# A change to a kernel

A Trainium2 kernel in raw Bass. Each change is traced through the code before it is run; then its result is given, and at the end why.

## The inputs

From the reference program:

~~~python
D_MODEL = 1024
BATCH = 1
SEQ = 256
DEPTH = 1
D_MIX = D_MODEL
D_A = D_MIX // 2
D_B = D_MIX - D_A
HEAD_CH = 64
N_HEADS_A = D_A // HEAD_CH
N_HEADS_B = D_B // HEAD_CH
CONV_A_WIDTH = 3
CONV_B_WIDTH = 31
D_IN = 3 * D_A + 2 * D_B
N_GROUPS = 4
EXPERTS_PER_GROUP = 8
N_EXPERTS = N_GROUPS * EXPERTS_PER_GROUP
TOP_K_IN_GROUP = 2
D_EXPERT = D_MODEL // 2
EPS = 1e-6
DEPTH_2 = 2
CHUNK = 64
HEAD_DIM = 64
H_A = 8
LEFT_CHUNKS = 8
REL_MAX = 256
H_B = 4
H_C = 8
H_IDX = 4
D_IDX = 64
TOPK_MAX = 256
H_X = 4
MEM_LEN = 256
D_FF = -(-8 * D_MODEL // (3 * 256)) * 256
QB = 128
ROPE_THETA = 10000.0
W_A = H_A * HEAD_DIM
W_B = H_B * 2 * HEAD_DIM
W_C = H_C * HEAD_DIM
IN_SPLITS = (W_A, W_A, W_A, W_B, W_B, W_B, W_C, W_C, W_C, H_IDX * D_IDX, D_IDX, H_IDX, 3 * D_MODEL)
N_IN = 3 * W_A + 3 * W_B + 3 * W_C + H_IDX * D_IDX + D_IDX + H_IDX + 3 * D_MODEL
REL_TABLE = CHUNK + REL_MAX
_drawn_inputs = setup_inputs
def setup_inputs(seed=0):
    out = dict(first_inputs(seed))
    for name, value in second_inputs(seed + 1).items():
        if name != "x":
            out[name + "_2"] = value
    return out
def setup_inputs(seed=0):
    import zlib
    import numpy as np
    out = dict(_drawn_inputs(seed))
    spreads = {}
    factors = {'b_route_group': 8.0, 'b_route_expert': 3.048, 'norm_cross_2': 6.014, 'mem_norm_2': 4.153}
    for name, (base, spread) in spreads.items():
        noise = np.random.default_rng([zlib.crc32(name.encode()), seed]).standard_normal(out[name].shape)
        drawn = base * np.exp(spread * noise) if base else spread * noise
        out[name] = __import__('jax').numpy.asarray(drawn.astype(out[name].dtype))
    for name, factor in factors.items():
        out[name] = (out[name] * factor).astype(out[name].dtype)
    return out
~~~

## The kernel

This version passes the check below. Parts that the changes do not touch are left out, as marked.

~~~python
from contextlib import ExitStack
import numpy as np
import concourse.bass as bass
from concourse import mybir
F32 = mybir.dt.float32
F32R = mybir.dt.float32r
I32 = mybir.dt.int32
ALU = mybir.AluOpType
ACT = mybir.ActivationFunctionType
AX = mybir.AxisListType
P = 128
SEQ = 256
D = 1024
KD = D // P
TT = SEQ // P
HALF = 512
D_A = 512
CH = 64
TAPS_A, TAPS_B = 3, 31
PAD_A, PAD_B = 1, 15
EPS = 1e-6
N_GROUPS, PER_GROUP = 4, 8
N_EXPERTS = N_GROUPS * PER_GROUP
PAIRS = N_EXPERTS // 2
D_EXPERT = 512
SLOTS = 64
MAX_PASSES = SEQ // SLOTS
LAYERS = 2
CHUNK = 64
REL = 320
REL_ROW = CHUNK + REL
TOPK = min(256, SEQ // 4)
D_FF = 2816
KF = D_FF // P
SCALE = float(CH) ** -0.5
NEG = -1.0e30
LAYER_LINKS = 124
TAKEN = -3.0e38
RING = 6
RAW = 3
PARTS = 4
PIECE = 4096
DUOS = 4
DUO = 1024
CONST = {}
# ... lines 46 to 51 left out
N_CONST = _at
# ... lines 53 to 68 left out
MIX_PIECES = [("w_in", c) for c in (3, 4, 0, 2, 1)] + [("w_out", 0), ("w_out", 1)]
MIX_SLOTS = [0, 1, 2, 3, 4, 5, 4]
Q_A, K_A, V_A, Q_B, K_B, V_B, Q_C, K_C, V_C = (("in", 512 * i, 512) for i in range(9))
IDX = ("in", 4608, 324)
GATES = [("in", 4932 + 512 * i, 512) for i in range(6)]
DOWN = [(0, 3), (3, 6), (6, 9), (9, 12), (12, 15), (15, 18), (18, 22)]
LAYER_PIECES = ([Q_A, K_A, V_A, Q_B, K_B, V_B, IDX] + GATES[:2] + [Q_C, K_C, V_C] + GATES[2:]
                + [("up", b) for b in range(3)] + [("out", 0), ("out", 1), ("kv_x",), ("q_x",), ("o_x",)]
                + [("gu", i) for i in range(KF // 2)] + [("down", i) for i in range(len(DOWN))])
N_MIX, N_LAYER = len(MIX_PIECES), len(LAYER_PIECES)
assert N_LAYER % RAW == 0
def is_split(piece):
    return piece[0] in ("out", "gu", "down") or (piece[0] == "in" and piece[2] == HALF)
def chunks_of(piece):
    if not is_split(piece):
        return 0
    return DOWN[piece[1]][1] - DOWN[piece[1]][0] if piece[0] == "down" else 4
SPLIT_THROUGH = [sum(chunks_of(p) for p in LAYER_PIECES[:i + 1]) for i in range(N_LAYER)]
DIRECT_THROUGH = [sum(not is_split(p) for p in LAYER_PIECES[:i + 1]) for i in range(N_LAYER)]
N_CHUNKS, N_DIRECT = SPLIT_THROUGH[-1], DIRECT_THROUGH[-1]
LAST_CHUNKS = N_CHUNKS - SPLIT_THROUGH[N_LAYER - RAW - 1]
LOADS = [2 if p[0] == "gu" else 1 for p in LAYER_PIECES]
EARLY = (["x0", "x1", "n_mix"] + [f"win{i}" for i in range(5)] + ["mem0", "mem1", "n_mem"]
         + ["ln_mean", "ln_var", "heads0", "heads1", "wout0", "wout1", "n_ffn", "tok0", "tok1", "logits", "rank"])
LATE = ["n_final"]
LAST = ["n_last", "out0", "out1"]
UNITS = ([("A", c, t) for c in range(4) for t in range(TT)] + [("B", c, t) for c in range(4) for t in range(TT)]
         + [("C", c, t) for c in range(4) for t in range(TT)] + [("X", c, t) for c in range(2) for t in range(TT)])
N_UNITS = len(UNITS)
ROPES = ["qb", "kb", "idx", "qc", "kc"]
# ... lines 99 to 111 left out
def gate_parts(starts, piece, gate):
    return {s + o: [("gates", piece + i, gate + i, o)] for i, s in enumerate(starts) for o in range(4)}
WORK = ([("norm", "mix"), ("lam",), ("proj", 0, "qa"), ("proj", 1, "ka"), ("proj_v", 2, "va"),
# ... lines 115 to 173 left out
WORK_SPLIT = with_splits(WORK)
POOL_CHUNKS = range(SPLIT_THROUGH[8], SPLIT_THROUGH[11])
def low_parts(n, on_pool):
    return sum((j in POOL_CHUNKS) == on_pool for j in range(n + 1))
NORM_OF = {0: "mix", 19: None, 24: "ffn"}
# ... lines 179 to 184 left out
        elif kind in ("proj", "proj_v"):
# ... lines 186 to 213 left out
def seat(names, before, at):
    units = others = 0
    for name in names:
        assert name not in at, name
        if name.startswith("u_"):
            d, units = units % 3, units + 1
        elif name.startswith("g_"):
            d = 3
        else:
            d, others = others % DUOS, others + 1
        at[name] = (d, before[d])
        before[d] += 1
def build(nc, x, mem, cst, vec1, vec2, relpad, w_in, w_out, w1, w3, w2, w_in_2, w_up_a, w_up_b, w_up_c,
# ... lines 227 to 235 left out
    with ExitStack() as ctx:
        def sb(name, shape, dt=F32):
            return ctx.enter_context(nc.sbuf_tensor(name, shape, dt))
        def sem(name):
            return ctx.enter_context(nc.semaphore(name))
        psum = ctx.enter_context(nc.psum_tensor("psum", [P, DUOS, DUO], F32))
        with ExitStack() as first_block:
            ring = first_block.enter_context(nc.sbuf_tensor("ring", [P, RING, PIECE], F32))
# ... lines 244 to 258 left out
        with ExitStack() as feed_forward:
            act_parts = feed_forward.enter_context(nc.sbuf_tensor("act_parts", [P, 2, 24, SEQ], F32R))
        act_hi, act_lo = act_parts[:, 0], act_parts[:, 1]
        big = sb("big", [P, 24 * SEQ])
        qk = sb("qk", [P, 16 * SEQ])
        vals = sb("vals", [P, 2, TT, HALF])
        outs = sb("outs", [P, 3, 4, SEQ])
# ... lines 266 to 277 left out
        def c(name):
            a, b = CONST[name]
            return consts[:, a:b]
        def g1(name):
            a, b = VEC1[name]
            return v1[:, a:b]
        def g2(name):
            a, b = VEC2[name]
            return v2[:, a:b]
        ident = c("ident")
# ... lines 288 to 292 left out
        tok_mix, tok_cross, tok_last = rtok[:, 4:6], rtok[:, 6:8], rtok[:, 8:10]
        def view(t, at, *dims):
            n = int(np.prod(dims))
            ap = t[:, at:at + n]
            if len(dims) == 2:
                return ap.rearrange("p (a b) -> p a b", a=dims[0])
            if len(dims) == 3:
                return ap.rearrange("p (a b c) -> p a b c", a=dims[0], b=dims[1])
            return ap
# ... lines 302 to 308 left out
        yT = view(big, 0, KD, SEQ)
        mem_std = score[:]
        root_heads = view(big, 4096, KD, SEQ)
        htok = view(big, 0, TT, D)
        sel = view(big, 2048, TT, 2, SLOTS)
        selw = view(big, 2048 + 256, TT, 2, SLOTS)
        xs = view(big, 2048 + 512, KD, P)
        selwT = view(big, 2048 + 512 + 1024, SEQ)
        silu1 = view(big, 3840 + 256, D_EXPERT)
        hid = view(big, 3840 + 768, D_EXPERT)
        hidT = view(big, 3840 + 1280, 4, P)
        ysb = view(qk, 0, D)
        gates = view(big, 0, 24, SEQ)
        heads = {n: view(qk, 4 * SEQ * i, 4, SEQ) for i, n in enumerate(("qa", "ka", "qb", "kb"))}
# ... lines 323 to 333 left out
        def small(*dims):
            n = int(np.prod(dims))
            at = used[0]
            used[0] += n
            assert used[0] <= 1024
            return view(route, at, *dims) if len(dims) > 1 else route[:, at:at + n]
        G, E = N_GROUPS, PER_GROUP
# ... lines 341 to 353 left out
        rank = small(TT, N_EXPERTS)
# ... lines 355 to 360 left out
        (ident_in, up_half, consts_in, mem_in, squares_a, x_in, vec2_in, turned, sq_ready, sums_done, std_ready, h_ready, x_ready,
         dve_chain, pad_ready, conv_a_ready, yb_raw, centred, silu_b, y_ready,
         logits_done, gexp_ready, gneg_ready, d12_ready, e12_ready, member_ready, ranks_done, passes_ready,
         sel_ready, gathered, xs_ready, selwT_ready, w1_done, w3_done, silu1_ready, hid_ready, hidT_done, hidT_ready,
         w2_done, ysb_ready, scat_done, scat_added, moe_chain,
         lam_dot, lam_exp, rot_done, cos_ready, rope_ready, idx_raw, idx_done, relu_ready, selneg_ready,
         scores_done, rowmax_ready, exp_ready, probs_ready, probsT_done, probsT_ready, attn_done, subln_ready,
# ... lines 368 to 370 left out
         act_ready, tanh_in) = (sem(n) for n in (
            "ident_in up_half consts_in mem_in squares_a x_in vec2_in turned sq_ready sums_done std_ready h_ready x_ready "
            "dve_chain pad_ready conv_a_ready yb_raw centred silu_b y_ready "
            "logits_done gexp_ready gneg_ready d12_ready e12_ready member_ready ranks_done passes_ready "
            "sel_ready gathered xs_ready selwT_ready w1_done w3_done silu1_ready hid_ready hidT_done hidT_ready "
            "w2_done ysb_ready scat_done scat_added moe_chain "
            "lam_dot lam_exp rot_done cos_ready rope_ready idx_raw idx_done relu_ready selneg_ready "
            "scores_done rowmax_ready exp_ready probs_ready probsT_done probsT_ready attn_done subln_ready "
# ... lines 379 to 382 left out
        def duo(name):
            return psum[:, seats[name][0], :]
        def enter(eng, name, l=0):
            d, n = seats[name]
            eng.wait_ge(duo_free[d], l * layer_tenancies[d] + n + 1)
        def freed(eng, name, l=0):
            d, n = seats[name]
            eng.wait_ge(duo_free[d], l * layer_tenancies[d] + n + 2)
        def free_of(name):
            return duo_free[seats[name][0]]
        def slot_of(i):
            return ring[:, MIX_SLOTS[i], :]
        def done_piece(eng, i):
            eng.wait_ge(piece_done, i + 1)
        def arrived(eng, i):
            eng.wait_ge(ring_full[MIX_SLOTS[i]], MIX_SLOTS[:i + 1].count(MIX_SLOTS[i]) * 16)
        def raw_of(i):
            return raw[:, i % RAW, :]
        def raw_arrived(eng, i, l):
            so_far = sum(LOADS[j] for j in range(i % RAW, i + 1, RAW))
            a_layer = sum(LOADS[j] for j in range(i % RAW, N_LAYER, RAW))
            eng.wait_ge(raw_full[i % RAW], (l * a_layer + so_far) * 16)
        def product_done(eng, i, l):
            if is_split(LAYER_PIECES[i]):
                eng.wait_ge(chunk_used, l * N_CHUNKS + SPLIT_THROUGH[i] + PARTS)
            else:
                eng.wait_ge(direct_done, l * N_DIRECT + DIRECT_THROUGH[i])
        def parts_ready(eng, n, l, before=0):
            if n in POOL_CHUNKS:
                eng.wait_ge(w_lo_pool_ready, l * len(POOL_CHUNKS) + low_parts(n, True))
            else:
                eng.wait_ge(w_lo_ready, (l - before) * (N_CHUNKS - len(POOL_CHUNKS)) + low_parts(n, False) + LAST_CHUNKS)
        def low_part(eng, n, l):
            eng.wait_ge(w_hi_ready, l * N_CHUNKS + n + 1)
            if eng is nc.gpsimd:
                eng.sem_inc(held, 1)
            return eng.tensor_tensor(chunk_part(w_lo, n), chunk_raw(n), chunk_part(w_hi, n).bitcast(F32), ALU.subtract)
        def raw_free(eng, i, l):
            before = (i - RAW) % N_LAYER
            if is_split(LAYER_PIECES[before]):
                parts_ready(eng, SPLIT_THROUGH[before] - 1, l, int(i < RAW))
            else:
                assert i >= RAW
                eng.wait_ge(direct_done, l * N_DIRECT + DIRECT_THROUGH[before])
        def chunk_source(n):
            i = next(j for j in range(N_LAYER) if SPLIT_THROUGH[j] > n)
            return i, n - (SPLIT_THROUGH[i] - chunks_of(LAYER_PIECES[i]))
        def chunk_raw(n):
            i, o = chunk_source(n)
            if LAYER_PIECES[i][0] == "down":
                return view(raw_of(i), o * D, KD, P)
            whole = view(raw_of(i), 0, KD, HALF)
            return whole[:, 2 * o:2 * o + 2, :] if is_values(i) else whole[:, :, o * P:(o + 1) * P]
        def is_values(i):
            return LAYER_PIECES[i] in (V_A, V_B, V_C)
        def buffer_user(n):
            if n >= PARTS:
                return n - PARTS
            return next(j for j in range(N_CHUNKS - PARTS, N_CHUNKS) if j % PARTS == n) - N_CHUNKS
        def chunk_part(parts, n):
            i, _ = chunk_source(n)
            dims = (2, HALF) if is_values(i) else (KD, P)
            return view(parts[:, n % PARTS, :], 0, *dims)
        def linker(eng, chain, per=0, index=0):
            linked = [0]
            def link(ins):
                linked[0] += 1
                ins.then_inc(chain, 1)
                eng.wait_ge(chain, index * per + linked[0])
            return link, linked
        def moe_ap(w):
            return w.rearrange("l e (k p) n -> (l e) p k n", p=P)
        w1_v, w3_v, w2_v = moe_ap(w1), moe_ap(w3), moe_ap(w2)
        def expert_cols(ap, q):
            return ap[:, :, bass.ds(q * 2, 2)].unsqueeze(3).broadcast_to([P, TT, 2, SLOTS])
        def unit_aps(u):
            kind, cc, qt = UNITS[u]
            nk = SEQ if kind == "X" else P * (qt + 1)
            if kind == "X":
                q, k = qx, kx
            else:
                q, k = {"A": (heads["qa"], heads["ka"]), "B": (heads["qb"], heads["kb"]),
                        "C": (heads["qc"], heads["kc"])}[kind]
            return kind, cc, qt, nk, q, k
        block = ctx.enter_context(nc.Block())
        @block.sync
        def _(sp):
            sp.dma_start(ident, cst[:, 0:P]).then_inc(ident_in, 16)
            sp.dma_start(xtok, x.rearrange("b (t p) d -> p (b t) d", p=P)).then_inc(x_in, 16)
            sp.dma_start(consts[:, P:N_CONST], cst[:, P:N_CONST]).then_inc(consts_in, 16)
# ... lines 473 to 484 left out
            def load_pair(q, n):
                for at, done, src, k, last in ((0, w1_done, w1_v, KD, 1), (2, w3_done, w3_v, KD, 3),
                                               (4, w2_done, w2_v, 4, N_MIX - 1)):
                    if n is None:
                        done_piece(sp, last)
                    else:
                        sp.wait_ge(done, n + 1)
                    for e in range(2):
                        sp.dma_start(view(ring[:, at + e, :], 0, k, PIECE // k),
                                     src[bass.ds(q * 2 + e, 1)].rearrange("a p k n -> (a p) k n")
                                     ).then_inc(moe_full[at + e], 16)
            load_pair(0, None)
            with sp.Fori(1, PAIRS) as q:
# ... lines 498 to 519 left out
                    def rows(w, k):
                        return w[bass.ds(l, 1)].rearrange("a (k p) n -> (a p) k n", p=P)
# ... lines 522 to 550 left out
        def _(pe):
            mm = pe.matmul
            def transpose_tokens(names, src):
                for half, name in enumerate(names):
                    enter(pe, name)
                    to = view(duo(name), 0, 4, SEQ)
                    for k in range(4):
                        for t in range(TT):
                            kk = half * 4 + k
                            last = pe.transpose(to[:, k, t * P:(t + 1) * P], src[:, t, kk * P:(kk + 1) * P], ident)
                    last.then_inc(turned, 1)
            def sums(name, mean, source, chunks, l=0):
                enter(pe, name, l)
                for k in range(chunks):
                    last = mm(duo(name)[:, 0:SEQ], mean, source[:, k, :], start=(k == 0), stop=(k == chunks - 1))
                last.then_inc(sums_done, 1)
            def project(w, name, rhs, done, l=0, chunks=4, k_chunks=KD, width=HALF):
                enter(pe, name, l)
                w = view(w, 0, k_chunks, width)
                to = view(duo(name), 0, 4, SEQ)
                for o in range(chunks):
                    for k in range(k_chunks):
                        last = mm(to[:, o, :], w[:, k, o * P:(o + 1) * P], rhs[:, k, :],
                                  start=(k == 0), stop=(k == k_chunks - 1))
                last.then_inc(done, 1)
            def split_chunk(i, o, to, l):
                n = SPLIT_THROUGH[i] - 4 + o
                parts_ready(pe, n, l)
                hi, lo = chunk_part(w_hi, n), chunk_part(w_lo, n)
                for k in range(KD):
                    mm(to, hi[:, k, :], h_hi[:, k, :], start=(k == 0), stop=False)
                    mm(to, lo[:, k, :], h_hi[:, k, :], start=False, stop=False)
                for k in range(KD):
                    last = mm(to, hi[:, k, :], h_lo[:, k, :], start=False, stop=(k == KD - 1))
                last.then_inc(chunk_used, 1)
            def layer_sums(which, l):
                at = {"mix": 0, "cross": 1, "ffn": 2}[which]
                pe.wait_ge(sums8_ready, l * 3 + at + 1)
                name = f"l_{which}"
                enter(pe, name, l)
                if which != "cross":
                    last = mm(duo(name)[:, 0:SEQ], c("mean_model"), sums8[:], start=True, stop=True)
                if which != "ffn":
                    for t in range(TT):
                        last = mm(duo(name)[:, SEQ + 2 * t:SEQ + 2 * t + 2], sums8[:, t * P:(t + 1) * P],
                                  c("mean_model")[:, 0:2], start=True, stop=True)
                last.then_inc(sums_done, 1)
# ... lines 598 to 633 left out
            def split_project(i, name, l):
                if i in NORM_OF:
                    first_project(i, name, l)
                    return
                enter(pe, name, l)
                for o in range(4):
                    split_chunk(i, o, view(duo(name), 0, 4, SEQ)[:, o, :], l)
# ... lines 641 to 697 left out
            n_pass = pe.value_load(passes[0:1, 0:1], min_val=1, max_val=MAX_PASSES)
            for credit in (w1_done, w3_done, w2_done):
                pe.sem_inc(credit, 1)
            def gather(n, follows):
                pe.wait_ge(sel_ready, n + 1)
                g = view(psum[:, 1, :], 0, KD, P)
                for k in range(KD):
                    for t in range(TT):
                        mm(g[:, k, :], htok[:, t, k * P:(k + 1) * P],
                           sel[:, t].rearrange("p e s -> p (e s)"), start=(t == 0), stop=(t == TT - 1))
                if follows:
                    pe.wait_ge(ysb_ready, n)
                for t in range(TT):
                    last = pe.transpose(psum[:, 2, t * P:(t + 1) * P], selw[:, t].rearrange("p e s -> p (e s)"), ident)
                last.then_inc(gathered, 1)
            def turn(n, more_follow):
                pe.wait_ge(xs_ready, n + 1)
                for at, bank, done in ((0, 0, w1_done), (2, 1, w3_done)):
                    for e in range(2):
                        pe.wait_ge(moe_full[at + e], n * 16 + 16)
                    for k in range(KD):
                        for e in range(2):
                            rows = slice(e * SLOTS, (e + 1) * SLOTS)
                            last = mm(psum[rows, 1, bank * 512:bank * 512 + 512], xs[:, k, rows],
                                      view(ring[:, at + e, :], 0, KD, D_EXPERT)[:, k, :],
                                      start=(k == 0), stop=(k == KD - 1), skip_group_check=True)
                    last.then_inc(done, 1)
                pe.wait_ge(hid_ready, n + 1)
                pe.wait_ge(scat_added, n * 2 + 2)
                for f in range(4):
                    last = pe.transpose(psum[:, 3, 512 + f * P:512 + (f + 1) * P], hid[:, f * P:(f + 1) * P], ident)
                last.then_inc(hidT_done, 1)
                pe.wait_ge(hidT_ready, n + 1)
                pe.wait_ge(selwT_ready, n + 1)
                for e in range(2):
                    pe.wait_ge(moe_full[4 + e], n * 16 + 16)
                for f in range(4):
                    for half in range(2):
                        for e in range(2):
                            rows = slice(e * SLOTS, (e + 1) * SLOTS)
                            last = mm(psum[rows, 2, half * 512:half * 512 + 512], hidT[:, f, rows],
                                      view(ring[:, 4 + e, :], 0, 4, D)[:, f, half * 512:half * 512 + 512],
                                      start=(f == 0), stop=(f == 3), skip_group_check=True)
                last.then_inc(w2_done, 1)
                if more_follow:
                    gather(n + 1, True)
                pe.wait_ge(ysb_ready, n + 1)
                for half, d in enumerate((0, 3)):
                    for k in range(4):
                        kk = half * 4 + k
                        last = mm(view(psum[:, d, :], 0, 4, SEQ)[:, k, :], ysb[:, kk * P:(kk + 1) * P], selwT,
                                  start=True, stop=True)
                    last.then_inc(scat_done, 1)
            with pe.Fori(0, n_pass) as p:
                gather(p * PAIRS, False)
                with pe.Fori(0, PAIRS - 1) as q:
                    turn(p * PAIRS + q, True)
                turn(p * PAIRS + (PAIRS - 1), False)
            pe.wait_ge(scat_added, n_pass * (2 * PAIRS) + 2)
            pe.wait_ge(sq_ready, 6)
            sums("n_final", c("mean_model"), sq, KD)
            pe.sem_inc(chunk_used, PARTS)
# ... lines 760 to 977 left out
        def _(act_e):
            nca = nc.scalar
            def f(out_ap, in_ap, func, **kw):
                return nca.activation(out_ap, in_ap, func, **kw)
            def copy(out_ap, in_ap):
                return nca.activation(out_ap, in_ap, ACT.Copy)
            def root(name, sums_no, l=0, per=0):
                act_e.wait_ge(sums_done, l * per + sums_no)
                return f(std[:], duo(name)[:, 0:SEQ], ACT.Sqrt, bias=eps[:])
# ... lines 987 to 996 left out
            done_piece(act_e, 0)
            copy(ub[:, :, PAD_B:PAD_B + SEQ], view(duo("win0"), 0, 4, SEQ)).then_inc(free_of("win0"), 1)
            done_piece(act_e, 1)
            f(sg, view(duo("win1"), 0, 4, SEQ), ACT.Sigmoid).then_inc(free_of("win1"), 1)
            done_piece(act_e, 2)
            copy(ua[:, :, PAD_A:PAD_A + SEQ], view(duo("win2"), 0, 4, SEQ)).then_inc(free_of("win2"), 1)
            done_piece(act_e, 4)
            copy(ab, view(duo("win4"), 0, 4, SEQ)).then_inc(free_of("win4"), 1)
            for half in range(2):
                act_e.wait_ge(turned, half + 3)
                copy(hT[:, half * 4:half * 4 + 4, :], view(duo(f"mem{half}"), 0, 4, SEQ)).then_inc(free_of(f"mem{half}"), 1)
            freed(act_e, "mem0")
            freed(act_e, "mem1")
# ... lines 1010 to 1030 left out
            root("n_ffn", 7).then_inc(std_ready, 1)
            for t in range(TT):
                act_e.wait_ge(turned, 5 + t)
                copy(htok[:, t, :], duo(f"tok{t}")).then_inc(free_of(f"tok{t}"), 1)
            act_e.wait_ge(gneg_ready, 1)
            f(gexp, gexp, ACT.Exp).then_inc(gexp_ready, 1)
            act_e.wait_ge(d12_ready, 1)
            f(e12, d12, ACT.Exp).then_inc(e12_ready, 1)
            act_e.wait_ge(passes_ready, 1)
            n_pass = act_e.value_load(passes[0:1, 0:1], min_val=1, max_val=MAX_PASSES)
            def gathered_tokens(n):
                act_e.wait_ge(gathered, n + 1)
                copy(xs, view(psum[:, 1, :], 0, KD, P)).then_inc(xs_ready, 1)
            def combination():
                copy(selwT, psum[:, 2, 0:SEQ]).then_inc(selwT_ready, 1)
            def turn(n, more_follow):
                act_e.wait_ge(w1_done, n + 2)
                f(silu1, psum[:, 1, 0:512], ACT.Silu).then_inc(silu1_ready, 1)
                act_e.wait_ge(hidT_done, n + 1)
                copy(hidT, view(psum[:, 3, 512:1024], 0, 4, P)).then_inc(hidT_ready, 1)
                act_e.wait_ge(w2_done, n + 2)
                copy(ysb, psum[:, 2, :]).then_inc(ysb_ready, 1)
                if more_follow:
                    gathered_tokens(n + 1)
                act_e.wait_ge(scat_done, n * 2 + 2)
                if more_follow:
                    combination()
            with act_e.Fori(0, n_pass) as p:
                gathered_tokens(p * PAIRS)
                combination()
                with act_e.Fori(0, PAIRS - 1) as q:
                    turn(p * PAIRS + q, True)
                turn(p * PAIRS + (PAIRS - 1), False)
            act_e.wait_ge(scat_added, n_pass * (2 * PAIRS) + 2)
            f(sq[:], xT[:], ACT.Square).then_inc(sq_ready, 1)
            root("n_final", 8).then_inc(std_ready, 1)
            with act_e.Fori(0, LAYERS) as l:
                for w in WORK_SPLIT:
                    kind = w[0]
                    if kind == "split":
# ... lines 1071 to 1074 left out
                        act_e.wait_ge(chunk_used, l * N_CHUNKS + PARTS + buffer_user(n) + 1)
                        copy(chunk_part(w_hi, n), chunk_raw(n)).then_inc(w_hi_ready, 1)
                    elif kind == "norm" and w[1] != "cross":
                        for half in range(2):
# ... lines 1079 to 1097 left out
                    elif kind == "proj" and w[2] not in ("qa", "ka"):
                        product_done(act_e, w[1], l)
                        name = w[2]
                        copy(heads[name], view(duo(f"p_{name}"), 0, 4, SEQ)).then_inc(free_of(f"p_{name}"), 1)
                    elif kind == "proj_v":
                        product_done(act_e, w[1], l)
# ... lines 1104 to 1178 left out
        def _(v):
            link, linked = linker(v, dve_chain)
            def wide(ap, shape):
                return ap.broadcast_to(shape)
            def gained(gain, half):
                part = slice(half * 4, half * 4 + 4)
                v.tensor_tensor(hT[:, part, :], xT[:, part, :], gain[:, part].unsqueeze(2).broadcast_to([P, 4, SEQ]),
                                ALU.mult).then_inc(xg_ready, 1)
            def over_chunks():
                v.tensor_reduce(sums8[:], sq[:].rearrange("p k t -> p t k"), AX.X, ALU.add).then_inc(sums8_ready, 1)
            def norm(name, std_no, src, gain, dst):
                v.wait_ge(std_ready, std_no)
                link(v.reciprocal(rstd[:], std[:]))
                for k in range(KD):
                    last = v.scalar_tensor_tensor(dst[:, k, :], src[:, k, :], gain[:, k:k + 1], rstd[:], ALU.mult, ALU.mult)
                    if k == 0:
                        last.then_inc(free_of(name), 1)
                last.then_inc(h_ready, 1)
# ... lines 1197 to 1230 left out
            v.tensor_tensor(cb, cb, duo("ln_mean")[:, 0:SEQ].unsqueeze(1).broadcast_to([P, 4, SEQ]),
                            ALU.subtract).then_inc(centred, 1)
            v.wait_ge(centred, 1)
            v.sem_inc(free_of("ln_mean"), 1)
# ... lines 1235 to 1263 left out
            for half in range(2):
                done_piece(v, 5 + half)
                part = xT[:, half * 4:half * 4 + 4, :]
                v.tensor_tensor(part, part, view(duo(f"wout{half}"), 0, 4, SEQ), ALU.add).then_inc(free_of(f"wout{half}"), 1)
            norm("n_ffn", 5, xT, g1("norm_ffn"), hT)
            v.wait_ge(logits_done, 1)
            nl = G + N_EXPERTS
            v.tensor_tensor(logit, view(duo("logits"), 0, TT, nl),
                            g1("route_b").unsqueeze(1).broadcast_to([P, TT, nl]), ALU.add).then_inc(free_of("logits"), 1)
            freed(v, "logits")
            lg, lex = logit[:, :, 0:G], logit[:, :, G:nl]
            def bc(ap, n):
                return ap.broadcast_to([P, TT, n])
            def first_of(dst, values_ap, peak, tmp, tmp_max, n):
                order = c("first")[:, 0:n].unsqueeze(1).broadcast_to([P, TT, n])
                link(v.tensor_tensor(tmp, values_ap, bc(peak, n), ALU.is_equal))
                link(v.tensor_tensor(tmp, tmp, order, ALU.mult))
                link(v.tensor_reduce(tmp_max, tmp, AX.X, ALU.max))
                link(v.tensor_tensor(dst, tmp, bc(tmp_max, n), ALU.is_equal))
            link(v.tensor_reduce(gmax, lg, AX.X, ALU.max))
            v.tensor_tensor(gexp, lg, bc(gmax, G), ALU.subtract).then_inc(gneg_ready, 1)
            first_of(gone, lg, gmax, gc, gcm, G)
            gone8 = gone.rearrange("p t g -> p (t g)").unsqueeze(2).broadcast_to([P, TT * G, E])
# ... lines 1287 to 1293 left out
            link(v.tensor_reduce(m2, le2, AX.X, ALU.max))
            v.tensor_tensor(d12, m2, m1, ALU.subtract).then_inc(d12_ready, 1)
            first_of(f2, le2, m2, fc, fm, E)
            v.wait_ge(gexp_ready, 1)
# ... lines 1298 to 1322 left out
            v.sem_inc(free_of("rank"), 1)
# ... lines 1324 to 1328 left out
            v.wait_ge(passes_ready, 1)
            n_pass = v.value_load(passes[0:1, 0:1], min_val=1, max_val=MAX_PASSES)
            v.sem_inc(scat_added, 2)
            slots = c("iota").unsqueeze(1).unsqueeze(1).broadcast_to([P, TT, 2, SLOTS])
            def choose(q, n):
                v.tensor_tensor(sel, slots, expert_cols(rank, q), ALU.is_equal).then_inc(moe_chain, 1)
                v.wait_ge(moe_chain, n + 1)
                v.tensor_tensor(selw, sel, expert_cols(combine2, q), ALU.mult).then_inc(sel_ready, 1)
            def turn(q, n, more_follow):
                v.wait_ge(silu1_ready, n + 1)
                v.wait_ge(w3_done, n + 2)
                v.tensor_tensor(hid, silu1, psum[:, 1, 512:1024], ALU.mult).then_inc(hid_ready, 1)
                if more_follow:
                    choose(q + 1, n + 1)
                for half, d in enumerate((0, 3)):
                    v.wait_ge(scat_done, n * 2 + half + 1)
                    part = xT[:, half * 4:half * 4 + 4, :]
                    v.tensor_tensor(part, part, view(psum[:, d, :], 0, 4, SEQ), ALU.add).then_inc(scat_added, 1)
            with v.Fori(0, n_pass) as p:
                choose(0, p * PAIRS)
                with v.Fori(0, PAIRS - 1) as q:
                    turn(q, p * PAIRS + q, True)
                turn(PAIRS - 1, p * PAIRS + (PAIRS - 1), False)
                v.tensor_scalar(rank, rank, -float(SLOTS), None, ALU.add).then_inc(shifted, 1)
                v.wait_ge(shifted, p + 1)
            v.wait_ge(scat_added, n_pass * (2 * PAIRS) + 2)
            norm("n_final", 6, xT, g1("norm_final"), xT)
            v.wait_ge(h_ready, 4)
            with v.Fori(0, LAYERS) as l:
                link, linked = linker(v, layer_chain, LAYER_LINKS, l)
                for w in WORK_SPLIT:
# ... lines 1360 to 1367 left out
                    elif kind == "h_low":
# ... lines 1369 to 1371 left out
                        v.tensor_tensor(h_lo[:, part, :], hT[:, part, :], h_hi[:, part, :].bitcast(F32),
                                        ALU.subtract).then_inc(h_lo_ready, 1)
                    elif w == ("norm", "cross"):
                        v.wait_ge(sq_ready, l * 4 + 6 + 3)
# ... lines 1376 to 1589 left out
    turn = np.zeros((P, P), f)
    for to in range(P):
# ... lines 1592 to 1604 left out
def kernel(x, norm_mix_g, w_in, conv_a_w, conv_b_w, conv_b_bias, ln_b_g, ln_b_b, beta_a, beta_b, w_out,
# ... lines 1606 to 1611 left out
    def cols(a):
        a = np.asarray(a)
        a = a.reshape(-1, a.shape[-1] // P, P)
        return np.transpose(a, (2, 0, 1)).reshape(P, -1)
    def rows(a):
        a = np.asarray(a).reshape(1, -1)
        return np.broadcast_to(a, (P, a.shape[1]))
# ... lines 1619 to 1641 left out
    args = [nc.dram_tensor(n, a.shape, mybir.dt.from_np(a.dtype), kind="ExternalInput").ap() for n, a in arrays.items()]
    out = nc.dram_tensor("out", (1, SEQ, D), F32, kind="ExternalOutput").ap()
# ... lines 1644 to 1646 left out
~~~

## The check

Each version is built for the chip and then run in the instruction-level simulator with its race detector on. The run must end, and the outputs must be finite and agree with the reference within bounds. A version can fail by a data race, a semaphore race, a deadlock, NaN or inf, wrong values, a read of memory that it has not written, or a refusal by the build. The simulator fills memory that was never written with NaN and refuses most reads of bytes that still belong to an earlier tile. The race detector takes semaphore waits and drains, with what follows from them, as order. Queue order serves between TensorE's matmuls and transposes, except in the row-tile case below; on another engine it does not order a compute instruction's write after an earlier compute instruction's read, whatever the distance. It also counts as data races, when nothing orders them, two engines on one PSUM bank and 32-partition quadrant, reads included; two matmuls from different row tiles of one tiling mode into one bank and quadrant; and two Pool instructions in which different Q7 cores both read or both write the same 16 partitions, the cores being counted from each operand's start partition. A wait on an engine's compute instruction covers its earlier compute instructions. Most reads of SBUF or PSUM bytes last written under another tensor's name are refused, padding included.

## Change 1, to the kernel above

~~~diff
--- before.py
+++ after.py
@@ -259,6 +259,8 @@
         with ExitStack() as feed_forward:
             act_parts = feed_forward.enter_context(nc.sbuf_tensor("act_parts", [P, 2, 24, SEQ], F32R))
         act_hi, act_lo = act_parts[:, 0], act_parts[:, 1]
+        with ExitStack() as experts:
+            moe_parts = experts.enter_context(nc.sbuf_tensor("moe_parts", [P, 2 * TT * D + TT * 4 * SLOTS], F32R))
         big = sb("big", [P, 24 * SEQ])
         qk = sb("qk", [P, 16 * SEQ])
         vals = sb("vals", [P, 2, TT, HALF])
@@ -309,14 +311,14 @@
         yT = view(big, 0, KD, SEQ)
         mem_std = score[:]
         root_heads = view(big, 4096, KD, SEQ)
-        htok = view(big, 0, TT, D)
-        sel = view(big, 2048, TT, 2, SLOTS)
-        selw = view(big, 2048 + 256, TT, 2, SLOTS)
-        xs = view(big, 2048 + 512, KD, P)
-        selwT = view(big, 2048 + 512 + 1024, SEQ)
-        silu1 = view(big, 3840 + 256, D_EXPERT)
-        hid = view(big, 3840 + 768, D_EXPERT)
-        hidT = view(big, 3840 + 1280, 4, P)
+        htok_hi, htok_lo = view(moe_parts, 0, TT, D), view(moe_parts, TT * D, TT, D)
+        sel = view(moe_parts, 2 * TT * D, TT, 4 * SLOTS)
+        selw = view(big, 4608, TT, 4 * SLOTS)
+        selwT = view(big, 5120, 2, SEQ)
+        silu1 = view(big, 5632, D_EXPERT)
+        hid = view(qk, D, D_EXPERT)
+        hidT = view(qk, D + D_EXPERT, 4, P)
+        xs = outs[:, 0:2].rearrange("p a k n -> p (a k) n")
         ysb = view(qk, 0, D)
         gates = view(big, 0, 24, SEQ)
         heads = {n: view(qk, 4 * SEQ * i, 4, SEQ) for i, n in enumerate(("qa", "ka", "qb", "kb"))}
@@ -361,7 +363,7 @@
         (ident_in, up_half, consts_in, mem_in, squares_a, x_in, vec2_in, turned, sq_ready, sums_done, std_ready, h_ready, x_ready,
          dve_chain, pad_ready, conv_a_ready, yb_raw, centred, silu_b, y_ready,
          logits_done, gexp_ready, gneg_ready, d12_ready, e12_ready, member_ready, ranks_done, passes_ready,
-         sel_ready, gathered, xs_ready, selwT_ready, w1_done, w3_done, silu1_ready, hid_ready, hidT_done, hidT_ready,
+         sel_ready, gathered, xs_ready, selT_done, selwT_ready, htok_ready, w1_done, w3_done, silu1_ready, hid_ready, hidT_done, hidT_ready,
          w2_done, ysb_ready, scat_done, scat_added, moe_chain,
          lam_dot, lam_exp, rot_done, cos_ready, rope_ready, idx_raw, idx_done, relu_ready, selneg_ready,
          scores_done, rowmax_ready, exp_ready, probs_ready, probsT_done, probsT_ready, attn_done, subln_ready,
@@ -372,7 +374,7 @@
             "ident_in up_half consts_in mem_in squares_a x_in vec2_in turned sq_ready sums_done std_ready h_ready x_ready "
             "dve_chain pad_ready conv_a_ready yb_raw centred silu_b y_ready "
             "logits_done gexp_ready gneg_ready d12_ready e12_ready member_ready ranks_done passes_ready "
-            "sel_ready gathered xs_ready selwT_ready w1_done w3_done silu1_ready hid_ready hidT_done hidT_ready "
+            "sel_ready gathered xs_ready selT_done selwT_ready htok_ready w1_done w3_done silu1_ready hid_ready hidT_done hidT_ready "
             "w2_done ysb_ready scat_done scat_added moe_chain "
             "lam_dot lam_exp rot_done cos_ready rope_ready idx_raw idx_done relu_ready selneg_ready "
             "scores_done rowmax_ready exp_ready probs_ready probsT_done probsT_ready attn_done subln_ready "
@@ -451,10 +453,10 @@
                 eng.wait_ge(chain, index * per + linked[0])
             return link, linked
         def moe_ap(w):
-            return w.rearrange("l e (k p) n -> (l e) p k n", p=P)
+            return w.rearrange("l e (p k) n -> (l e) p k n", p=P)
         w1_v, w3_v, w2_v = moe_ap(w1), moe_ap(w3), moe_ap(w2)
         def expert_cols(ap, q):
-            return ap[:, :, bass.ds(q * 2, 2)].unsqueeze(3).broadcast_to([P, TT, 2, SLOTS])
+            return ap[:, :, bass.ds(q * 4, 4)].unsqueeze(3).broadcast_to([P, TT, 4, SLOTS])
         def unit_aps(u):
             kind, cc, qt = UNITS[u]
             nk = SEQ if kind == "X" else P * (qt + 1)
@@ -698,37 +700,60 @@
             n_pass = pe.value_load(passes[0:1, 0:1], min_val=1, max_val=MAX_PASSES)
             for credit in (w1_done, w3_done, w2_done):
                 pe.sem_inc(credit, 1)
-            def gather(n, follows):
-                pe.wait_ge(sel_ready, n + 1)
-                g = view(psum[:, 1, :], 0, KD, P)
-                for k in range(KD):
-                    for t in range(TT):
-                        mm(g[:, k, :], htok[:, t, k * P:(k + 1) * P],
-                           sel[:, t].rearrange("p e s -> p (e s)"), start=(t == 0), stop=(t == TT - 1))
-                if follows:
-                    pe.wait_ge(ysb_ready, n)
+            pe.wait_ge(htok_ready, 2 * TT)
+            def gather(n, duos):
+                pe.wait_ge(sel_ready, duos + 1)
+                for half, d in enumerate((0, 3)):
+                    pe.wait_ge(scat_added, n * 2 + half + 1)
+                    g = view(psum[:, d, :], 0, 4, SEQ)
+                    for k in range(4):
+                        kk = half * 4 + k
+                        for t in range(TT):
+                            for part in (htok_hi, htok_lo):
+                                last = mm(g[:, k, :], part[:, t, kk * P:(kk + 1) * P], sel[:, t, :],
+                                          start=(t == 0 and part is htok_hi), stop=(t == TT - 1 and part is htok_lo))
+                    last.then_inc(gathered, 1)
+            def turn_weights(pair):
                 for t in range(TT):
-                    last = pe.transpose(psum[:, 2, t * P:(t + 1) * P], selw[:, t].rearrange("p e s -> p (e s)"), ident)
-                last.then_inc(gathered, 1)
-            def turn(n, more_follow):
-                pe.wait_ge(xs_ready, n + 1)
+                    last = pe.transpose(psum[:, 1, t * P:(t + 1) * P], selw[:, t, pair * P:(pair + 1) * P], ident)
+                last.then_inc(selT_done, 1)
+            def scatter(n, at, half):
+                d = (0, 3)[half]
+                if half == 0:
+                    pe.wait_ge(ysb_ready, n + 1)
+                pe.wait_ge(scat_added, n * 2 + half + 1)
+                for k in range(4):
+                    kk = half * 4 + k
+                    last = mm(view(psum[:, d, :], 0, 4, SEQ)[:, k, :], ysb[:, kk * P:(kk + 1) * P], selwT[:, at, :],
+                              start=True, stop=True)
+                last.then_inc(scat_done, 1)
+            def turn(n, duos, pair, more_follow):
+                if pair == 0:
+                    pe.wait_ge(xs_ready, duos * 2 + 2)
+                pe.wait_ge(selwT_ready, n + 2)
                 for at, bank, done in ((0, 0, w1_done), (2, 1, w3_done)):
                     for e in range(2):
                         pe.wait_ge(moe_full[at + e], n * 16 + 16)
                     for k in range(KD):
                         for e in range(2):
                             rows = slice(e * SLOTS, (e + 1) * SLOTS)
-                            last = mm(psum[rows, 1, bank * 512:bank * 512 + 512], xs[:, k, rows],
+                            cols = slice(pair * P + e * SLOTS, pair * P + (e + 1) * SLOTS)
+                            last = mm(psum[rows, 1, bank * 512:bank * 512 + 512], xs[:, k, cols],
                                       view(ring[:, at + e, :], 0, KD, D_EXPERT)[:, k, :],
                                       start=(k == 0), stop=(k == KD - 1), skip_group_check=True)
                     last.then_inc(done, 1)
+                scatter(n, 1 - pair, 0)
                 pe.wait_ge(hid_ready, n + 1)
-                pe.wait_ge(scat_added, n * 2 + 2)
                 for f in range(4):
-                    last = pe.transpose(psum[:, 3, 512 + f * P:512 + (f + 1) * P], hid[:, f * P:(f + 1) * P], ident)
+                    last = pe.transpose(psum[:, 2, f * P:(f + 1) * P], hid[:, f * P:(f + 1) * P], ident)
                 last.then_inc(hidT_done, 1)
+                scatter(n, 1 - pair, 1)
+                if pair == 0:
+                    turn_weights(1)
+                elif more_follow:
+                    gather(n + 1, duos + 1)
+                    turn_weights(0)
                 pe.wait_ge(hidT_ready, n + 1)
-                pe.wait_ge(selwT_ready, n + 1)
                 for e in range(2):
                     pe.wait_ge(moe_full[4 + e], n * 16 + 16)
                 for f in range(4):
@@ -739,21 +764,17 @@
                                       view(ring[:, 4 + e, :], 0, 4, D)[:, f, half * 512:half * 512 + 512],
                                       start=(f == 0), stop=(f == 3), skip_group_check=True)
                 last.then_inc(w2_done, 1)
-                if more_follow:
-                    gather(n + 1, True)
-                pe.wait_ge(ysb_ready, n + 1)
-                for half, d in enumerate((0, 3)):
-                    for k in range(4):
-                        kk = half * 4 + k
-                        last = mm(view(psum[:, d, :], 0, 4, SEQ)[:, k, :], ysb[:, kk * P:(kk + 1) * P], selwT,
-                                  start=True, stop=True)
-                    last.then_inc(scat_done, 1)
             with pe.Fori(0, n_pass) as p:
-                gather(p * PAIRS, False)
-                with pe.Fori(0, PAIRS - 1) as q:
-                    turn(p * PAIRS + q, True)
-                turn(p * PAIRS + (PAIRS - 1), False)
-            pe.wait_ge(scat_added, n_pass * (2 * PAIRS) + 2)
+                gather(p * PAIRS, p * (PAIRS // 2))
+                turn_weights(0)
+                with pe.Fori(0, PAIRS // 2 - 1) as q:
+                    for pair in range(2):
+                        turn(p * PAIRS + q * 2 + pair, p * (PAIRS // 2) + q, pair, True)
+                for pair in range(2):
+                    turn(p * PAIRS + (PAIRS - 2 + pair), p * (PAIRS // 2) + (PAIRS // 2 - 1), pair, False)
+            for half in range(2):
+                scatter(n_pass * PAIRS, 1, half)
+            pe.wait_ge(scat_added, n_pass * (2 * PAIRS) + 4)
             pe.wait_ge(sq_ready, 6)
             sums("n_final", c("mean_model"), sq, KD)
             pe.sem_inc(chunk_used, PARTS)
@@ -1031,37 +1052,41 @@
             root("n_ffn", 7).then_inc(std_ready, 1)
             for t in range(TT):
                 act_e.wait_ge(turned, 5 + t)
-                copy(htok[:, t, :], duo(f"tok{t}")).then_inc(free_of(f"tok{t}"), 1)
+                copy(htok_hi[:, t, :].rearrange("q (k p) -> q k p", k=KD),
+                     duo(f"tok{t}").rearrange("q (p k) -> q k p", k=KD)).then_inc(htok_ready, 1)
             act_e.wait_ge(gneg_ready, 1)
             f(gexp, gexp, ACT.Exp).then_inc(gexp_ready, 1)
             act_e.wait_ge(d12_ready, 1)
             f(e12, d12, ACT.Exp).then_inc(e12_ready, 1)
             act_e.wait_ge(passes_ready, 1)
             n_pass = act_e.value_load(passes[0:1, 0:1], min_val=1, max_val=MAX_PASSES)
-            def gathered_tokens(n):
-                act_e.wait_ge(gathered, n + 1)
-                copy(xs, view(psum[:, 1, :], 0, KD, P)).then_inc(xs_ready, 1)
-            def combination():
-                copy(selwT, psum[:, 2, 0:SEQ]).then_inc(selwT_ready, 1)
-            def turn(n, more_follow):
+            def gathered_tokens(duos):
+                for half, d in enumerate((0, 3)):
+                    act_e.wait_ge(gathered, duos * 2 + half + 1)
+                    copy(xs[:, half * 4:half * 4 + 4, :], view(psum[:, d, :], 0, 4, SEQ)).then_inc(xs_ready, 1)
+            def combination(n, pair):
+                act_e.wait_ge(selT_done, n + 2)
+                copy(selwT[:, pair, :], psum[:, 1, 0:SEQ]).then_inc(selwT_ready, 1)
+            def turn(n, duos, pair, more_follow):
                 act_e.wait_ge(w1_done, n + 2)
                 f(silu1, psum[:, 1, 0:512], ACT.Silu).then_inc(silu1_ready, 1)
                 act_e.wait_ge(hidT_done, n + 1)
-                copy(hidT, view(psum[:, 3, 512:1024], 0, 4, P)).then_inc(hidT_ready, 1)
+                copy(hidT, view(psum[:, 2, 0:512], 0, 4, P)).then_inc(hidT_ready, 1)
+                if pair == 1 and more_follow:
+                    gathered_tokens(duos + 1)
+                if pair == 0 or more_follow:
+                    combination(n + 1, 1 - pair)
                 act_e.wait_ge(w2_done, n + 2)
                 copy(ysb, psum[:, 2, :]).then_inc(ysb_ready, 1)
-                if more_follow:
-                    gathered_tokens(n + 1)
-                act_e.wait_ge(scat_done, n * 2 + 2)
-                if more_follow:
-                    combination()
             with act_e.Fori(0, n_pass) as p:
-                gathered_tokens(p * PAIRS)
-                combination()
-                with act_e.Fori(0, PAIRS - 1) as q:
-                    turn(p * PAIRS + q, True)
-                turn(p * PAIRS + (PAIRS - 1), False)
-            act_e.wait_ge(scat_added, n_pass * (2 * PAIRS) + 2)
+                gathered_tokens(p * (PAIRS // 2))
+                combination(p * PAIRS, 0)
+                with act_e.Fori(0, PAIRS // 2 - 1) as q:
+                    for pair in range(2):
+                        turn(p * PAIRS + q * 2 + pair, p * (PAIRS // 2) + q, pair, True)
+                for pair in range(2):
+                    turn(p * PAIRS + (PAIRS - 2 + pair), p * (PAIRS // 2) + (PAIRS // 2 - 1), pair, False)
+            act_e.wait_ge(scat_added, n_pass * (2 * PAIRS) + 4)
             f(sq[:], xT[:], ACT.Square).then_inc(sq_ready, 1)
             root("n_final", 8).then_inc(std_ready, 1)
             with act_e.Fori(0, LAYERS) as l:
@@ -1266,6 +1291,17 @@
                 part = xT[:, half * 4:half * 4 + 4, :]
                 v.tensor_tensor(part, part, view(duo(f"wout{half}"), 0, 4, SEQ), ALU.add).then_inc(free_of(f"wout{half}"), 1)
             norm("n_ffn", 5, xT, g1("norm_ffn"), hT)
+            for t in range(TT):
+                v.wait_ge(htok_ready, 2 * t + 1)
+                v.tensor_tensor(htok_lo[:, t, :].rearrange("q (k p) -> q k p", k=KD),
+                                duo(f"tok{t}").rearrange("q (p k) -> q k p", k=KD),
+                                htok_hi[:, t, :].rearrange("q (k p) -> q k p", k=KD).bitcast(F32),
+                                ALU.subtract).then_inc(htok_ready, 1)
+                v.wait_ge(htok_ready, 2 * t + 2)
+                v.sem_inc(free_of(f"tok{t}"), 1)
+            v.memset(ysb, 0.0).then_inc(ysb_ready, 1)
+            v.memset(selwT[:, 1, :], 0.0).then_inc(selwT_ready, 1)
+            v.sem_inc(selT_done, 1)
             v.wait_ge(logits_done, 1)
             nl = G + N_EXPERTS
             v.tensor_tensor(logit, view(duo("logits"), 0, TT, nl),
@@ -1329,29 +1365,40 @@
             v.wait_ge(passes_ready, 1)
             n_pass = v.value_load(passes[0:1, 0:1], min_val=1, max_val=MAX_PASSES)
             v.sem_inc(scat_added, 2)
-            slots = c("iota").unsqueeze(1).unsqueeze(1).broadcast_to([P, TT, 2, SLOTS])
-            def choose(q, n):
-                v.tensor_tensor(sel, slots, expert_cols(rank, q), ALU.is_equal).then_inc(moe_chain, 1)
-                v.wait_ge(moe_chain, n + 1)
-                v.tensor_tensor(selw, sel, expert_cols(combine2, q), ALU.mult).then_inc(sel_ready, 1)
-            def turn(q, n, more_follow):
-                v.wait_ge(silu1_ready, n + 1)
-                v.wait_ge(w3_done, n + 2)
-                v.tensor_tensor(hid, silu1, psum[:, 1, 512:1024], ALU.mult).then_inc(hid_ready, 1)
-                if more_follow:
-                    choose(q + 1, n + 1)
+            slots = c("iota").unsqueeze(1).unsqueeze(1).broadcast_to([P, TT, 4, SLOTS])
+            def choose(q, duos):
+                v.tensor_tensor(sel.rearrange("p t (e s) -> p t e s", s=SLOTS), slots, expert_cols(rank, q), ALU.is_equal
+                                ).then_inc(moe_chain, 1)
+                v.wait_ge(moe_chain, duos + 1)
+                v.tensor_tensor(selw.rearrange("p t (e s) -> p t e s", s=SLOTS),
+                                sel.bitcast(F32).rearrange("p t (e s) -> p t e s", s=SLOTS), expert_cols(combine2, q), ALU.mult
+                                ).then_inc(sel_ready, 1)
+            def add_scattered(n):
                 for half, d in enumerate((0, 3)):
                     v.wait_ge(scat_done, n * 2 + half + 1)
                     part = xT[:, half * 4:half * 4 + 4, :]
                     v.tensor_tensor(part, part, view(psum[:, d, :], 0, 4, SEQ), ALU.add).then_inc(scat_added, 1)
+            def turn(q, n, duos, pair, more_follow):
+                v.wait_ge(silu1_ready, n + 1)
+                v.wait_ge(w3_done, n + 2)
+                v.tensor_tensor(hid.rearrange("s (f p) -> s f p", f=4), silu1.rearrange("s (p f) -> s f p", f=4),
+                                psum[:, 1, 512:1024].rearrange("s (p f) -> s f p", f=4), ALU.mult).then_inc(hid_ready, 1)
+                add_scattered(n)
+                if pair == 0 and more_follow:
+                    v.wait_ge(selT_done, n + 3)
+                    choose(q + 1, duos + 1)
             with v.Fori(0, n_pass) as p:
-                choose(0, p * PAIRS)
-                with v.Fori(0, PAIRS - 1) as q:
-                    turn(q, p * PAIRS + q, True)
-                turn(PAIRS - 1, p * PAIRS + (PAIRS - 1), False)
+                v.wait_ge(selT_done, p * PAIRS + 1)
+                choose(0, p * (PAIRS // 2))
+                with v.Fori(0, PAIRS // 2 - 1) as q:
+                    for pair in range(2):
+                        turn(q, p * PAIRS + q * 2 + pair, p * (PAIRS // 2) + q, pair, True)
+                for pair in range(2):
+                    turn(PAIRS // 2 - 1, p * PAIRS + (PAIRS - 2 + pair), p * (PAIRS // 2) + (PAIRS // 2 - 1), pair, False)
                 v.tensor_scalar(rank, rank, -float(SLOTS), None, ALU.add).then_inc(shifted, 1)
                 v.wait_ge(shifted, p + 1)
-            v.wait_ge(scat_added, n_pass * (2 * PAIRS) + 2)
+            add_scattered(n_pass * PAIRS)
+            v.wait_ge(scat_added, n_pass * (2 * PAIRS) + 4)
             norm("n_final", 6, xT, g1("norm_final"), xT)
             v.wait_ge(h_ready, 4)
             with v.Fori(0, LAYERS) as l:
~~~

### Trace

1. Hunks in diff order.
 - `moe_parts`: new F32R tensor, 2·2·1024 + 2·256 = 4608 words, in an ExitStack closed at once.
 - Views: `htok_hi`/`htok_lo`/`sel` in `moe_parts`; `selw`, `selwT`, `silu1` in `big`; `hid`, `hidT` in `qk`; `xs` in `outs`.
 - Semaphores `selT_done`, `htok_ready` added.
 - `moe_ap` rows become `(p k)`; `expert_cols` takes four experts.
 - PE: gather to duos 0 and 3, weight turn to duo 1, scatter delayed one pair, hidden transposes to duo 2.
 - ACT: high token copy, new gather and combination order.
 - DVE: low token part, tok frees, two memsets, one credit, new choose/add order.

2. Views. `big` uses 4608..5120 `selw`, 5120..5632 `selwT`, 5632..6144 `silu1`; its size is 24·256 = 6144, so it fits exactly. `moe_parts` is 18 KiB released before `big` is allocated, like `act_parts` (12288 words = `big` 6144 + `qk` 4096 + the 2048 words of `vals`). It therefore overlays words already spanned, and the live `big` views start at 4608, exactly past it. `qk`: `ysb` 0..1024, `hid` 1024..1536, `hidT` 1536..2048, disjoint. `xs` is (2·4)×256 words. `sel` and both htok parts are written and read under the `moe_parts` name.

3. Row order. Weight row is p·8+k, and `htok_hi` is filled by `"q (p k) -> q k p"`, so column block k holds features p·8+k. `w2` has k=4 and `hid` is written as `"s (p f) -> s f p"`, which matches. The low part subtracts the rounded high part in the same order.

4. Gather, duos 0. `sel_ready` 1, then `scat_added` 1 and 2, supplied by `v.sem_inc(scat_added, 2)`. It writes duos 0 and 3. ACT copies after `gathered` 1 and 2, giving `xs_ready` 2, which `turn` with pair 0 waits for. Scatter(0) then overwrites duo 0 only after that wait on PE. For the next duo, gather(n+1) half 0 waits 2n+3, which is the credit 2 plus 2n plus the first add of turn n. The same count holds at a middle turn, n=7: 17 = 2+14+1.

5. Delayed scatter. At n=0 `ysb_ready` must be 1, met by the memset; `selwT[:,1]` is zeroed before `selwT_ready` 1. Turn 0 needs `selwT_ready` 2: the memset plus combination(0,0). ACT's second such increment needs `selT_done` 3, hence the second PE weight turn, which follows that wait. So 2 has one meaning. At the end, adds are 2·(16·n_pass+1), plus 2 of credit, giving n_pass·32+4, as waited on all three engines.

6. `selT_done`: credit 1, turn_weights gives 2, 3 and so on. `choose` in pair 0 waits n+3, which includes turn_weights(1), so both readers of `sel` and `selw` have finished. A pass adds 16; the next pass waits p·16+1, which agrees.

7. Duo 2 and duo 1. Hidden transposes into psum 2 follow `ysb_ready` n+1, so ACT's read of the previous product has ended. `w2` products follow `hidT_ready`. turn_weights into psum 1 follows `hid_ready`, hence silu and the multiply; the next w1 waits for `selwT_ready`. Nothing open there. The changed `hid` write follows `w3_done` n+2, so old transposes are complete.

8. Memset of `selwT[:,1]` covers `big` 5376..5632, inside `root_heads` (4096..6144). DVE has waited `done_piece` 5 and 6, so the output projections are done. Earlier readers of `qk` 0..1024 and of `outs` are in left-out lines, so those stay unjudged.

9. Token handoff. ACT runs, for t = 0, 1, `act_e.wait_ge(turned, 5 + t)`, then a copy with `.then_inc(htok_ready, 1)`. DVE runs `v.wait_ge(htok_ready, 2 * t + 1)`, a subtract that increments `htok_ready`, then `v.wait_ge(htok_ready, 2 * t + 2)` and `v.sem_inc(free_of(f"tok{t}"), 1)`.
 By hand: ACT copy 0 gives 1. DVE passes its wait for 1 and starts subtract 0. DVE now waits for 2. Can anything but subtract 0 supply it?

10. ACT copy 1 needs only `turned` 6 and ACT's own queue order. Does the PE transposing tok1 depend on DVE's free of tok0? By `seat`, counting `EARLY` modulo 4, tok0 (index 18) sits in duo 2 and tok1 (index 19) in duo 3, whose previous tenant is wout0. DVE freed wout0 before `norm("n_ffn", ...)`. So tok1 does not wait for tok0's free, and no printed line makes copy 1 wait for subtract 0.
 The second increment can be copy 1 or subtract 0. After copy 0, both proceed concurrently, each over 1024 elements a partition. The wait for 2 therefore has two possible suppliers.

11. Consequence: if copy 1 lands first, DVE releases tok0's duo while subtract 0 may still read PSUM; the Trainium skill says the next instruction's DRAIN spacing is no data-visibility fence, and engines are ordered only through semaphores. For t=1, the wait for 3 takes copy 0, subtract 0 and copy 1 together, and 4 takes all four, so those are unambiguous. Only the value 2 is shared. PE's `pe.wait_ge(htok_ready, 2 * TT)` is also unambiguous.

12. Operand legality: the gather's matmuls pair F32R with F32R; `selw` reads `sel` bitcast; scalar and vector PSUM reads are single-source from PSUM. `attention`, `with_splits` and similar partly hidden parts do not touch this handoff.

13. Weighing. The expert loop's counts agree throughout. The handoff semaphore has increments from two unordered engines, and one wait, `htok_ready` ≥ 2, can be met by either; this exists on every schedule and comes before the expert loop. A PSUM hazard on duo 2 is only its possible consequence. The forecast is a semaphore race at `htok_ready`.

Verdict before the run: it fails with a semaphore race (chance of passing: 8 in 100).

### Result

The version failed with a semaphore race.

~~~text
SemaphoreRace: DVE (I-7647) waits for semaphore $153 htok_ready >= 2, which can be met by DVE (I-7645) (incremented it to 2) and also by Activation (I-6041) (incremented it to 3): on hardware the wait may pass after either.
~~~

## Trying a fix

Steps 9 to 11 found this fault: the wait is `2 * t + 2` at `t` 0, DVE (I-7645) is subtract 0, Activation (I-6041) is copy 1. Both copies must be counted first; counting from `TT` does that without another semaphore.

~~~diff
--- before.py
+++ after.py
@@ -1293,10 +1293,10 @@
             norm("n_ffn", 5, xT, g1("norm_ffn"), hT)
             for t in range(TT):
-                v.wait_ge(htok_ready, 2 * t + 1)
+                v.wait_ge(htok_ready, TT + t)
                 v.tensor_tensor(htok_lo[:, t, :].rearrange("q (k p) -> q k p", k=KD),
                                 duo(f"tok{t}").rearrange("q (p k) -> q k p", k=KD),
                                 htok_hi[:, t, :].rearrange("q (k p) -> q k p", k=KD).bitcast(F32),
                                 ALU.subtract).then_inc(htok_ready, 1)
-                v.wait_ge(htok_ready, 2 * t + 2)
+                v.wait_ge(htok_ready, TT + t + 1)
                 v.sem_inc(free_of(f"tok{t}"), 1)
             v.memset(ysb, 0.0).then_inc(ysb_ready, 1)
~~~

The first wait for 2 can be met only by the two copies, since both subtracts follow it. Values 3 and 4 then come only from DVE, and the PE wait for 4 still holds. Copy 1 needs duo 3, freed by wout0, and not tok0's release, so no deadlock is expected. The loop's printed counts agree. The remaining risk is a hidden fault in reused `qk`, `outs` or `big` bytes, whose earlier readers are left out. Chance of passing: 75 in 100.

The patched version passed the check.

The pass confirms the handoff and bears out no hidden fault in the reused bytes for this check; the patched version was not run on a chip. The ambiguity is cured with more order than needed: subtract 0 now follows copy 1, giving up their overlap. "Both copies must be counted first" is too strong: separate counters would not need it. "Copy 1 needs duo 3" guesses at left-out seating lines. No other printed place needs mending.

## Why change 1 failed

The deciding rule, that one wait must not be met by different unordered increments, comes from the message; the check only lists a semaphore race among the failures. Before the change ACT's copy was the one printed reader of each tok duo, and it carried the release itself.

On a chip the wait could pass early and free tok0's duo under subtract 0. Yet PE's printed writes to `psum[:, 2, ...]` follow its wait for all four increments; the seating lines are partly unprinted.

The trace in hindsight. Steps 9 to 11 decided it and hold: the wait values 1 to 4 were matched with the increments that supply them. Recounted and right: 4608 words, 12288 words, 17 at n=7, 16 `selT_done` per pass, and 32 per pass plus 4. Step 10's duos, 2 for tok0 and 3 for tok1, assume that left-out lines pass `EARLY` to `seat` first and in its listed order. Step 8 leaves `qk` and `outs` readers open, and step 12 dismisses hidden parts by guess; the patched version's pass settles these for the checker only. The trace named no separate second fault; step 13's PSUM hazard is a consequence of the same wait.

To carry over. When a handoff makes two engines increment one semaphore, list for each wait value every increment that could supply it. An increment that a `wait_ge` does not count is safe when it is ordered after the wait, or after the increments that the wait counts; when it is ordered after neither and could supply the value in place of a counted one, the wait is ambiguous.
